# A change to a kernel

A Trainium2 kernel in raw Bass. Each change is traced through the code before it is run; then its result is given, and at the end why.

## The inputs

From the reference program:

~~~python
D_MODEL = 1024
BATCH = 1
SEQ = 256
DEPTH = 2
GRID_W = 64
CTX_LEN = 256
HEAD_DIM = 64
N_SLOTS = D_MODEL // HEAD_DIM
CONV_CH = D_MODEL // 2
CONV_W = 3
NA_HEADS = N_SLOTS // 2
NA_ROWS = 8
NA_COLS = 16
SWA_HEADS = N_SLOTS // 2
SWA_KV_HEADS = max(1, SWA_HEADS // 4)
SWA_WINDOW = 128
BLOCK = 128
DIFF_HEADS = N_SLOTS // 4
D_FF = 256 * math.ceil(8 * D_MODEL / 3 / 256)
N_EXPERTS = 8
TOP_K = 2
D_FF_EXPERT = D_FF // 2
ROPE_THETA = 10000.0
EPS = 1e-6
NEG = -1e30
N_EVEN = (DEPTH + 1) // 2
N_ODD = DEPTH // 2
NA_W = NA_HEADS * HEAD_DIM
EV_Q = 3 * CONV_CH + NA_W
EV_KV = 2 * NA_W
EV_OUT = CONV_CH + NA_W
C_Q = SWA_HEADS * HEAD_DIM
C_KV = SWA_KV_HEADS * HEAD_DIM
D_QK = DIFF_HEADS * 2 * HEAD_DIM
D_V = DIFF_HEADS * 2 * HEAD_DIM
OD_Q = C_Q + D_QK
OD_KV = 2 * C_KV + D_QK + D_V
OD_OUT = C_Q + D_V
DEPTH_2 = 1
A_HEAD_DIM = 64
A_HEADS_PER_GROUP = 4
A_GROUPS = ((128, 1), (512, 4), (2048, 16))
A_HEADS = A_HEADS_PER_GROUP * len(A_GROUPS)
B_HEADS = 8
B_NOPE = 64
def setup_inputs(seed=0):
    out = dict(first_inputs(seed))
    for name, value in second_inputs(seed + 1).items():
        if name != "x":
            out[name + "_2"] = value
    return out
def setup_inputs(seed=0):
    import zlib
    import numpy as np
    out = dict(_drawn_inputs(seed))
    spreads = {}
    factors = {'ev_q_g': 8.0,
     'ev_k_g': 8.0,
     'ev_rpb': 8.0,
     'od_cq_g': 8.0,
     'od_ck_g': 8.0,
     'od_sink': 8.0,
     'od_dq_g': 8.0,
     'od_dk_g': 5.448,
     'od_lam_q1': 3.032,
     'od_lam_k2': 5.406,
     'b_gate_2': 8.0,
     'mla_q_norm_2': 3.251,
     'od_subln_g': 3.112}
    for name, (base, spread) in spreads.items():
        noise = np.random.default_rng([zlib.crc32(name.encode()), seed]).standard_normal(out[name].shape)
        drawn = base * np.exp(spread * noise) if base else spread * noise
        out[name] = jnp.asarray(drawn.astype(out[name].dtype))
    for name, factor in factors.items():
        out[name] = (out[name] * factor).astype(out[name].dtype)
    return out
~~~

## The kernel

This version passes the check below. Parts that the changes do not touch are left out, as marked.

~~~python
import itertools
import math
from collections import Counter
from contextlib import ExitStack
import numpy as np
import concourse.bass as bass
from concourse import mybir
F32 = mybir.dt.float32
R32 = mybir.dt.float32r
U32 = mybir.dt.uint32
I32 = mybir.dt.int32
ALU = mybir.AluOpType
ACT = mybir.ActivationFunctionType
AX = mybir.AxisListType
D = 1024
# ... lines 16 to 18 left out
KT = D // 128
# ... lines 20 to 24 left out
SHAPES = {
# ... lines 26 to 41 left out
WEIGHTS = ("ada_w", "ev_w_in", "ev_w_out", "ffn_w1", "ffn_w3", "ffn_w2", "od_w_in", "od_w_out", "moe_w1", "moe_w3",
           "moe_w2", "w_in_2", "mla_w_uq_2", "mla_w_ukv_2", "w_o_a_2", "w_o_b_2", "w_out_2", "w_ff1_2", "w_ff2_2")
VECTORS = (("c", 8), ("c_ctx", 8), ("n1a", 8), ("n1b", 8), ("n2a", 8), ("n2b", 8), ("norm_mix_pre_2", 8),
           ("norm_mlp_pre_2", 8), ("ev_conv_w", 12), ("mla_q_norm_2", 4), ("mla_kv_norm_2", 2), ("od_subln_g", 1),
           ("ev_q_g", 1), ("ev_k_g", 1), ("ada_b", 96))
VROW = {name: sum(n for _, n in VECTORS[:i]) for i, (name, _) in enumerate(VECTORS)}
def vectors(inputs):
    x = {name: inputs[name] for name, _ in VECTORS if name in SHAPES}
    for name, key in (("n1a", "norm1_g"), ("n2a", "norm2_g")):
# ... lines 51 to 53 left out
    return np.ascontiguousarray(np.concatenate([np.asarray(x[name]).reshape(n, 128) for name, n in VECTORS]).T)
def constants():
# ... lines 56 to 73 left out
    col = np.arange(64)
    c0 = np.clip(col - 8, 0, 48)
# ... lines 76 to 81 left out
    masks = [dist <= 128]
# ... lines 83 to 94 left out
    def then_inc(self, sem, n):
        return self
# ... lines 97 to 128 left out
        self.at, self.now, self.sems, self.counting, self.by = {}, Counter(), {}, True, {}
    def did(self, name, *key, by=1):
        sem = SEM_OF.get(name, name)
        self.now[sem] += by
        if self.counting:
            assert (name, *key) not in self.at, (name, key)
            assert self.by.setdefault(sem, self.engine) == self.engine, (name, sem)
            self.at[name, *key] = sem, self.now[sem]
        assert self.at[name, *key] == (sem, self.now[sem]), (name, key)
        return self.sems.get(sem), by
# ... lines 139 to 141 left out
class Due:
    def __init__(self, book, past=()):
        self.book, self.past = book, dict(past)
    def __call__(self, *events):
        if self.book.counting:
            return []
        out = {}
        for event in events:
            sem, at = self.book.at[event]
            if self.past.get(sem, 0) < at:
                self.past[sem] = out[sem] = at
        return [(self.book.sems[sem], at) for sem, at in out.items()]
    def inner(self):
        return Due(self.book, self.past)
class Weight:
    def __init__(self, name, shape, at=None, turned=False):
        self.name, self.at, self.turned = name, [(0, n) for n in shape] if at is None else at, turned
    def __getitem__(self, idx):
        idx = idx if isinstance(idx, tuple) else (idx,)
        spans, out = list(self.at), []
        for span in spans:
            if isinstance(span, int):
                out.append(span)
                continue
            want, idx = (idx[0], idx[1:]) if idx else (slice(None), ())
            a, b = span
            if isinstance(want, int):
                out.append(a + want)
            else:
# ... lines 171 to 182 stand in the diff
class Packed:
    def __init__(self):
        self.start, self.size, self.blocks = {}, Counter(), {}
    def place(self, w):
        key = w.key()
# ... lines 188 to 194 stand in the diff
        return self.start[key]
def v3(x, k):
    if isinstance(x, tuple):
        return tuple(v3(y, k) for y in x)
    return x.rearrange("p (k n) -> p k n", k=k)
def sub(x, *idx):
    return tuple(y[idx] for y in x)
# ... lines 202 to 206 left out
def _build(nc, ctx, I, cst_d, scr_d, out_d, packed):
    W = {name: Weight(name, SHAPES[name]) for name in WEIGHTS}
    book = Book()
    did = book.did
    FIRST, LAST = 16512, 229344
    def cols(name, col, n, dt=F32, parts=128):
        assert FIRST + 4 * (col + n) <= LAST, (name, col + n)
        return nc.alloc_sbuf_tensor_at(name, [parts, n], dt, offset=FIRST + 4 * col)[:, :]
    class Region:
        def __init__(self, name, col):
            self.name, self.col, self.n = name, col, 0
        def __call__(self, n, dt=F32, parts=128):
            self.n += 1
            x = cols(f"{self.name}{self.n}_", self.col, n, dt, parts)
            self.col += -(-n // 8) * 8
            return x
        def pair(self, n):
            return self(n, R32), self(n, R32)
        def some(self, count, n):
            return [self(n) for _ in range(count)]
# ... lines 227 to 231 left out
    VT, MODT = E0(256), E0(128)
# ... lines 233 to 237 left out
    WORK = SLOT0 + 3 * 4096
    slot_raw, slot_lo, slot_hi, slot_sum = [], [], [], []
    def slot(col):
# ... lines 241 to 250 left out
    PS = [ctx.enter_context(nc.psum_tensor(f"ps{i}", [128, 512], F32))[:, :] for i in range(8)]
    LA = Region("in", WORK)
    QT3, KT3 = v3(LA.pair(2048), 4), v3(LA.pair(2048), 4)
    V = LA(2048)
    V3 = V.rearrange("p (t f) -> p t f", t=4)
    XSa = Region("xs", LA.col).some(2, 1024)
    YC = v3(LA.pair(2048), 4)
    BREV = LA.some(2, 2048)
    LB0 = LA.col
    AT4a = v3(LA.pair(4096), KT)
    TMa = LA.some(2, 512)
    GC, CUB = LA(1024), LA(516)
# ... lines 263 to 277 stand in the diff
    XSf, TMf = LF.some(2, 1024), LF.some(3, 512)
    LF.col = LF0
# ... lines 280 to 294 left out
    A3.col = A30
# ... lines 296 to 308 left out
    M.col = M0
# ... lines 310 to 316 left out
    S = Region("mix", WORK)
# ... lines 318 to 328 left out
    S.col = S0
# ... lines 330 to 338 left out
    S.col = S1
# ... lines 340 to 347 left out
    T.col = T0
# ... lines 349 to 351 left out
    class Tile:
# ... lines 353 to 357 left out
        def lo(self):
            return v3(slot_lo[self.slot][:, 0:self.k * self.n], self.k)
        def hi(self):
            return v3(slot_hi[self.slot][:, 0:self.k * self.n], self.k)
    TILES = []
    lent = {}
    place, bank_of, emptied = {}, {}, {}
    def bank(*key):
        return PS[bank_of[key]]
    def empties(key, *events):
        if book.counting:
            emptied.setdefault(key, []).extend(events)
    xs_d = [I["x"][0, 0:128, :], I["x"][0, 128:256, :], I["ctx"][0, 0:128, :], I["ctx"][0, 128:256, :]]
    def col(name, k=0):
# ... lines 372 to 376 left out
    MODS = [(0, 0, sh1, 0), (0, 1, sc1, 0), (0, 2, GBC, 2), (0, 3, sh2, 0), (0, 4, sc2, 0), (0, 5, GBC, 2),
# ... lines 378 to 399 left out
    NORM = {
        "a": dict(after="x", free=[],
                  xs=[V[:, 0:1024], V[:, 1024:2048]] + XSa, tm=TMa, out=AT4a, tiles=4, mod=[
            groups("n1a", sc1, sh1, 0), groups("n1a", sc1, sh1, 1)]),
        "f": dict(after=("o", 0), free=[("prod", "o", 0, 1, 3), ("res", ("o", 0), 1, 3)],
                  xs=XSf * 2, tm=TMf, out=AT4f, tiles=4, mod=[
            groups("n2a", sc2, sh2, 0), groups("n2a", sc2, sh2, 1)]),
        "o": dict(after=("ff2", 1), free=[("prod", "ff2", 1, 1, 3), ("res", ("ff2", 1), 1, 3)],
                  xs=XSo * 2, tm=TMo, out=AT4o, tiles=4, mod=[
            groups("n1b", sc1b, sh1b, 0), groups("n1b", sc1b, sh1b, 1)]),
        "s": dict(after="moe", free=[("moe_h", 0), ("moe_h", 1)],
                  xs=XSs, tm=TMs, out=AT2s, tiles=2, mod=[((lambda k: col("norm_mix_pre_2", k)), None, [("vt",)])]),
        "t": dict(after="mix", free=[("post", "mix", t, h) for t in range(2) for h in range(2)],
                  xs=XSt, tm=TMt, out=AT2t, tiles=2, mod=[((lambda k: col("norm_mlp_pre_2", k)), None, [("vt",)])]),
# ... lines 414 to 439 left out
    def hd_free(r, ex, c, name):
        i = (r * 8 + ex) * 3 + c - 2
        return [(name, i // 24, i // 3 % 8, i % 3)] if i >= 0 else []
    def next_tiles(at, *events):
        n = max([place[event] for event in events], default=0)
        while at["tile"] < len(TILES):
            i, t = at["tile"], TILES[at["tile"]]
            if t.gate != at["gate"] or t.slot not in at["slots"] or i >= n + at["sums" if t.sums else "ahead"] or (t.prev is not None and t.prev > n - 2):
                return
            at["tile"] += 1
            yield i, t
    def again(e, at, body):
        for s, n in at["due"](("flag",)):
            e.wait_ge(s, n)
        taken = e.value_load(FLG[0:1, 0:1], min_val=0, max_val=1)
        outer, before = at["due"], Counter(book.now)
# ... lines 456 to 459 left out
        with e.Else():
            for name, n in list(book.now.items()):
                if n > before[name]:
                    if before[name]:
                        e.wait_ge(book.sems.get(name), before[name])
                    e.sem_inc(book.sems.get(name), n - before[name])
    def normed(N, p):
        return [(f, N, p, k0) for k0 in range(0, KT, 2) for f in ("nhi", "nlo")]
# ... lines 468 to 475 left out
    class Unit:
        def __init__(self, qk, v, group, cols, first, last, n, pre, sink=None, diff=False, skew=False):
            self.qk, self.v, self.group, self.cols, self.first, self.last = qk, v, group, cols, first, last
            self.n, self.pre, self.sink, self.diff, self.skew = n, pre, sink, diff, skew
            self.total = sum(k[1] for k in qk[0][1])
# ... lines 481 to 487 stand in the diff
                    self.slot_of[i, x] = c % len(p)
                    self.held[i, x] = c - len(p)
# ... lines 490 to 495 left out
        def P(self, i, x):
            return self.p[self.slot_of[i, x]][:, 0:self.units[i].total]
# ... lines 498 to 503 stand in the diff
        return ("ptc_a" if i % 2 else "ptc_v", st, i)
    def p_free(st, i, x):
# ... lines 506 to 580 left out
    def mla_units():
# ... lines 582 to 589 left out
                out.append(Unit([(q, keys)], v, t, slice(h * 64, (h + 1) * 64), h == 0, h == 7, [t * 8 + h], pre))
# ... lines 591 to 597 stand in the diff
        "a3": dict(fresh=[("pv", "a2", 23), ("latl", 1, 1)], masks=[], out_free=[("gate", 3, 1)]),
# ... lines 599 to 613 stand in the diff
        state = dict(tile=0, due=due, gate="", sums=iter(()))
        open_slots, turn_of = [0, 1, 2] + slot_e, Counter()
        last_in, after_slot, holder = {}, {}, {}
        def done(name, *key):
            if book.counting:
                place[name, *key] = state["tile"]
            return did(name, *key)
        def use(src, k, n, gate=""):
            i = state["tile"]
            state["tile"] += 1
            if book.counting:
                s = min(open_slots, key=lambda s: last_in.get(s, s - 100))
                packed.place(src)
                TILES.append(Tile(src, k, n, s, last_in.get(s), gate))
                last_in[s] = i
            t = TILES[i]
            for s, n_ in state["due"](("hi", i), ("lo", i)):
                e.wait_ge(s, n_)
            return t, t.hi(), t.lo()
        def sums(p, jj):
# ... lines 634 to 637 left out
            if book.counting:
                src = W["ada_w"][l, :, o:o + 256].t()
                packed.place(src)
                s = min(open_slots, key=lambda s: last_in.get(s, s - 100))
# ... lines 642 to 650 stand in the diff
        def consumed(t, *event):
            t.done = event
# ... lines 653 to 659 stand in the diff
            turn_of[ring] += 1
            if book.counting:
                bank_of[key] = b
            for s, n in state["due"](*emptied.get(holder.get(b), ())):
                e.wait_ge(s, n)
            holder[b] = key
            return PS[b]
        def mm3(out, L, R, start, stop):
            (lh, ll), (rh, rl) = L, R
            e.matmul(out, ll, rh, start=start, stop=False)
            e.matmul(out, lh, rl, start=False, stop=False)
            return e.matmul(out, lh, rh, start=False, stop=stop)
# ... lines 672 to 674 left out
        def proj(key, x, nt, K, src, n, ready, ring="8", stop=True):
            bs = [take(ring, *key, t) for t in range(nt)]
            kc = 2048 // n
            for k0 in range(0, K, kc):
                m = min(kc, K - k0)
                tile, hi, lo = use(src[k0 * 128:(k0 + m) * 128, :], m, n)
# ... lines 681 to 688 left out
                if k0 + m < K or not stop:
                    p.then_inc(*done("part", *key, k0))
                    consumed(tile, "part", *key, k0)
                else:
                    consumed(tile, "prod", *key, nt - 1)
            return bs
        def feat(key, x, src, f0, m, ntok, ready, ring):
            tile, hi, lo = use(src[:, f0 * 128:(f0 + m) * 128], KT, m * 128)
            per = 512 // ntok
            for j in range(m):
                if j % per == 0:
                    b = take(ring, *key, j // per)
                o = (j % per) * ntok
                for k in range(KT):
                    for s, n in state["due"](*ready):
                        e.wait_ge(s, n)
                    p = mm3(b[:, o:o + ntok], sub((hi, lo), slice(None), k, slice(j * 128, (j + 1) * 128)),
                            sub(x, slice(None), k, slice(0, ntok)), k == 0, k == KT - 1)
# ... lines 707 to 712 stand in the diff
            if kh == 0:
                take(ring, "mod", p, hf)
            b = bank("mod", p, hf)
            tile, hi, lo = use(W["ada_w"][l, kh * 512:kh * 512 + 512, at:at + 512], 4, 512)
# ... lines 717 to 722 left out
            m.then_inc(*done("mod", p, hf, kh))
            consumed(tile, "mod", p, hf, kh)
        def mod_spread(p, hf, ring):
# ... lines 726 to 732 left out
            m.then_inc(*done("spread", p, hf))
        def norm_turn(N, p):
            w = NORM[N]
            for k0 in range(0, KT, 2):
                b = take("6", "nt", N, p, k0)
                for k in (k0, k0 + 1):
                    for t in range(2):
                        for s, n in state["due"](xn(N, 2 * p + t)):
                            e.wait_ge(s, n)
# ... lines 742 to 748 stand in the diff
                    sums(p, jj)
                if A.has(i):
                    u = A.units[i]
# ... lines 752 to 758 stand in the diff
                            if isinstance(kap, tuple):
                                m = mm3(b[:, at:at + kn], q, kap, True, not by_pe)
                            else:
                                m = e.matmul(b[:, at:at + kn], q, kap, start=True, stop=not by_pe)
                            if by_pe:
# ... lines 764 to 772 stand in the diff
                    for c in range(A.units[j].total // 128):
                        m = tr(b[:, c * 128:(c + 1) * 128], p[:, c * 128:(c + 1) * 128])
                    m.then_inc(*done("turn", st, j))
                j = i - A.lag - 1
                if A.has(j):
# ... lines 778 to 786 left out
                    m.then_inc(*done("pv", st, j))
                j = i - A.lag - 3
# ... lines 789 to 802 stand in the diff
                e.wait_ge(s, n_)
            for c in range(n):
                m = tr(b[:, c * 128:(c + 1) * 128], src[:, c * 128:(c + 1) * 128])
            m.then_inc(*done("ht", *key))
# ... lines 807 to 819 left out
        w_ev = W["ev_w_in"][0]
        proj(("l0", "q"), x4(AT4a), 4, KT, w_ev[:, 1536:2048], 512, rdy("a"))
# ... lines 822 to 835 stand in the diff
        for half in range(2):
            proj(("o", 0, half), y0, 4, KT, W["ev_w_out"][0][:, half * 512:half * 512 + 512], 512, r0, "6")
        for p in range(2):
            norm_turn("f", p)
# ... lines 840 to 846 stand in the diff
            for f0 in range(0, 11, 2):
# ... lines 848 to 859 left out
        for c0, w_, kind in ODD:
# ... lines 861 to 922 left out
        def hidden(r, ex, c):
            f0, fw = CH[c]
            bs = {nm: take("8", "h" + nm, r, ex, c) for nm in ("1", "3")}
            for k0 in (0, 4):
                for nm in ("1", "3"):
                    tile, hi, lo = use(W["moe_w" + nm][0, ex, k0 * 128:(k0 + 4) * 128, f0:f0 + fw], 4, fw,
# ... lines 929 to 955 left out
        def experts(r):
            gather(r, 0)
            for ex in range(8):
# ... lines 959 to 966 left out
                for k0 in range(0, 11, 2):
                    m_ = min(2, 11 - k0)
                    tile, hi, lo = use(W["moe_w2"][0, ex, k0 * 128:(k0 + m_) * 128, :], m_, D, "again" if r else "")
# ... lines 970 to 1001 left out
        for g, (c0, w_) in enumerate(((2304, 512), (2816, 288))):
# ... lines 1003 to 1034 left out
        for nm, x, k_, st in (("a", OAT, 2, "a2"), ("b", OBT, 4, "a3")):
# ... lines 1036 to 1053 left out
        for k0 in range(0, 32, 2):
            tile, hi, lo = use(W["w_ff2_2"][k0 * 128:(k0 + 2) * 128, :], 2, D)
# ... lines 1056 to 1068 left out
                consumed(tile, "prod", "mlp2", 1, 1)
    def scalar_program(e):
        at = dict(tile=0, due=Due(book), gate="", ahead=2, sums=2, slots={0, 1, 2, *slot_e})
        def due(*events):
            return at["due"](*events)
        def feed(*events):
            for i, t in next_tiles(at, *events):
                if t.sums:
                    continue
                for s, n in due((f"raw{t.slot}", i)):
                    e.wait_ge(s, n)
                e.activation(t.hi(), t.raw(), ACT.Copy).then_inc(*did("hi", i))
# ... lines 1081 to 1095 left out
        def norm_turned(N, p):
# ... lines 1097 to 1115 left out
            norm_hi(N, p, KT - 2)
        def high(name, key, dst, src, *events):
# ... lines 1118 to 1126 stand in the diff
                        feed(("score", st, i, x))
                        for s, n in due(("neg", st, i, x), *p_free(st, i, x), *A.fresh):
# ... lines 1129 to 1134 left out
                if A.has(j) and j % 2:
# ... lines 1136 to 1138 left out
                    e.activation(A.PT(j), bank("turn", st, j)[:, 0:A.units[j].total],
                                 ACT.Copy).then_inc(*did("ptc_a", st, j))
# ... lines 1141 to 1161 left out
                if A.has(j) and A.units[j].last:
                    g = A.units[j].group
                    _, nc_, dst, t0 = A.fin[g]
# ... lines 1165 to 1189 left out
        def head_squares(w, t):
            feed(("prod", "l0", w, t))
            c = (4 if w == "k" else 0) + t
            for s, n in due(("prod", "l0", w, t), *([("hrd", *l0_head(c - 2))] if c > 1 else normed_lo("a", 1))):
                e.wait_ge(s, n)
            e.activation(TMa[c % 2], bank("l0", w, t), ACT.Square).then_inc(*did("hsq", w, t))
        def head_hi(w, t, dst):
            feed(("ht", w, t))
            high("qhi", (w, t), dst[0][:, :, t * 128:(t + 1) * 128], v3(XQ[t], 4), ("qsc", w, t))
        for t in range(4):
            head_squares("q", t)
        for t in range(4):
            feed(("prod", "l0", "v", t))
            if t % 2:
                for s, n in due(("prod", "l0", "v", t), ("nt", "a", 0, 6)):
                    e.wait_ge(s, n)
                e.activation(V3[:, t, :], bank("l0", "v", t), ACT.Copy).then_inc(*did("v_a", "l0", t))
# ... lines 1207 to 1233 stand in the diff
        norm_square("f", 0)
        norm_square("f", 1)
# ... lines 1236 to 1263 left out
        for i, nm in enumerate(("od_cq_g", "od_ck_g", "od_dq_g", "od_dk_g")):
            e.dma_start(GAIN[:, i * 64:(i + 1) * 64], I[nm].broadcast_to([128, 64])).then_inc(*did("l1", "g", i, by=16))
        for i, nm in enumerate(("od_lam_q1", "od_lam_k1", "od_lam_q2", "od_lam_k2")):
# ... lines 1267 to 1292 left out
        for c0, w_, kind in ODD:
# ... lines 1294 to 1483 left out
        for nm in ("woa", "wob"):
# ... lines 1485 to 1520 left out
        for k0 in range(0, 30, 2):
            feed(("mlp2p", k0))
# ... lines 1523 to 1529 stand in the diff
            at["chain"] += 1
            return did("v", at["chain"])
# ... lines 1532 to 1542 stand in the diff
                    e.wait_ge(s, n)
                e.tensor_tensor(t.lo(), t.raw(), t.hi().bitcast(F32), ALU.subtract).then_inc(*did("lo", i))
        def pump(n):
            for _ in itertools.islice(at["begun"] or (), n):
                pass
        def summed(i, t):
            p, jj = t.sums
            gate, nv = MODS[p][3], vectors_of(p)
            for s, n in due((f"raw{t.slot}", i), ("cb",), *gm_free(p)):
                e.wait_ge(s, n)
            for c in range(2):
                for v in range(nv):
# ... lines 1555 to 1559 left out
                    if (c, v) == (1, nv - 1):
                        m.then_inc(*did("msum", p, jj))
                    elif v == nv - 1:
                        m.then_inc(*link())
# ... lines 1564 to 1574 left out
            else:
                x = MODT_OF[p].rearrange("p (k v) -> p k v", v=2)[:, :, 0:nv]
# ... lines 1577 to 1582 stand in the diff
                e.wait_ge(s, n)
            e.tensor_copy(G16[0:n_, :], bank("gt", p)[0:n_, 0:128]).then_inc(*did("gcp", p))
            empties(("gt", p), ("gcp", p))
        def low(name, key, dst, src, hi, *events):
            for s, n in due(*events):
                e.wait_ge(s, n)
            e.tensor_tensor(dst, src, hi.bitcast(F32), ALU.subtract).then_inc(*did(name, *key))
        def means(name, key, x, w_, *events):
            for s, n in due(*events):
                e.wait_ge(s, n)
            e.tensor_scalar(x, x, 1.0 / w_, EPS, ALU.mult, ALU.add).then_inc(*did(name, *key))
        def norm_scale(N, t):
            means("nms", (N, t), SS[:, t:t + 1], D, ("nsq", N, t))
            if t % 2 == 0:
                for s, n in due(("nrs", N, t), ("nsq", N, t)):
                    e.wait_ge(s, n)
                e.tensor_scalar(NORM[N]["xs"][t], h_t[t], SS[:, t:t + 1], None, ALU.mult).then_inc(*did("xn_v", N, t))
# ... lines 1600 to 1603 left out
        def norm_turned(N, p):
            w = NORM[N]
            sc, sh, gains = w["mod"][p]
            for k0 in range(0, KT, 2):
# ... lines 1608 to 1621 left out
                if k0:
# ... lines 1623 to 1628 stand in the diff
            e.scalar_tensor_tensor(out=s3, in0=s3, scalar=1.0, in1=VT[:, VROW[name]:VROW[name] + 8], op0=ALU.add,
# ... lines 1630 to 1637 left out
        def spread(p, hf):
# ... lines 1639 to 1641 left out
            e.tensor_copy(MODS[p][2][:, hf * 8:hf * 8 + 8], bank("spread", p, hf)[:, 0:8]).then_inc(*did("spr", p, hf))
# ... lines 1643 to 1648 left out
            e.tensor_reduce(ss, heads(sq[:, 0:nh * hd]), AX.X, ALU.add).then_inc(*did("hrd", *key))
# ... lines 1650 to 1664 left out
        def finished(st, u, j):
# ... lines 1666 to 1687 left out
            else:
# ... lines 1689 to 1715 left out
                e.tensor_tensor(v3(e12, 3), v3(e12, 3), four(m4), ALU.mult).then_inc(*link())
# ... lines 1717 to 1722 left out
                e.tensor_tensor(t3, v3(o0[:, 256:512], 4), wb(1), ALU.mult).then_inc(*link())
                for s, n in linked():
                    e.wait_ge(s, n)
                e.tensor_tensor(y3, y3, t3, ALU.add).then_inc(*link())
                for s, n in linked():
                    e.wait_ge(s, n)
                e.tensor_tensor(t3, v3(o1[:, 0:256], 4), wb(2), ALU.mult).then_inc(*link())
                for s, n in linked():
                    e.wait_ge(s, n)
# ... lines 1732 to 1740 stand in the diff
                        b = bank("score", st, i, x)
# ... lines 1742 to 1745 left out
                        for _, kn, mask in keys:
                            if mask is not None and not u.skew:
                                e.tensor_tensor(b[:, o:o + kn], b[:, o:o + kn], mask, ALU.add).then_inc(*link())
# ... lines 1749 to 1752 left out
                        e.tensor_reduce(neg, b[:, 0:u.total], AX.X, ALU.max).then_inc(*link())
# ... lines 1754 to 1760 left out
                    if u.diff:
# ... lines 1762 to 1764 left out
                        e.reciprocal(RD[:, r], DEN[:, r]).then_inc(*link())
# ... lines 1766 to 1768 left out
                        e.tensor_tensor(one, one, LM[:, 4:5], ALU.mult).then_inc(*link())
# ... lines 1770 to 1772 left out
                        e.tensor_scalar(p1, p1, one, None, ALU.mult).then_inc(*link())
                        for s, n in linked():
# ... lines 1775 to 1781 stand in the diff
                    for s, n in due(("turn", st, j), *([("pv", st, j - 2)] if j > 1 else []), *A.fresh):
                        e.wait_ge(s, n)
                    e.tensor_copy(A.PT(j), bank("turn", st, j)[:, 0:A.units[j].total]).then_inc(*did("ptc_v", st, j))
# ... lines 1785 to 1789 left out
                if A.has(j) and A.units[j].last:
                    g = A.units[j].group
                    _, nc_, dst, t0 = A.fin[g]
                    feed(("fin", st, g))
                    low("flo", (st, g), dst[1][:, 0:nc_, t0:t0 + 128], v3(bank("fin", st, g)[:, 0:nc_ * 128], nc_),
# ... lines 1795 to 1801 stand in the diff
                e.wait_ge(s, n)
# ... lines 1803 to 1824 left out
        def l0_turned(w, t, dst):
            feed(("ht", w, t))
            for s, n in due(("ht", w, t)):
                e.wait_ge(s, n)
            e.tensor_scalar(XQ[t], bank("ht", w, t), col("ev_q_g" if w == "q" else "ev_k_g"), 0.125 if w == "q" else 1.0,
                            ALU.mult, ALU.mult).then_inc(*did("qsc", w, t))
            empties(("ht", w, t), ("qsc", w, t))
            r = slice(t * 128, (t + 1) * 128)
            low("qlo", (w, t), dst[1][:, :, r], v3(XQ[t], 4), dst[0][:, :, r], ("qhi", w, t))
# ... lines 1834 to 1844 left out
        for t in range(4):
# ... lines 1846 to 1885 stand in the diff
            for t in range(4):
# ... lines 1887 to 2002 left out
        for c0, w_, kind in ODD:
# ... lines 2004 to 2365 left out
        at = dict(due=Due(book))
        due = at["due"]
# ... lines 2368 to 2374 left out
        def gate_rows(p):
            n_ = MODS[p][3]
            rows = scr_d["gates"][p, 0:n_ * D]
            for s, n in due(("gcp", p)):
                e.wait_ge(s, n)
            e.dma_start(rows.rearrange("(r c) -> r c", c=128), G16[0:8 * n_, :]).then_inc(*did("gw", p, by=16))
            for s, n in due(("gw", p), *row_free(p)):
                e.wait_ge(s, n)
            e.dma_start(MODS[p][2], rows.rearrange("(o n) -> o n", o=1).broadcast_to([128, n_ * D])).then_inc(
                *did("sprb", p, by=16))
# ... lines 2385 to 2473 left out
        at = dict(tile=0, due=Due(book), gate="")
# ... lines 2475 to 2484 left out
        load_tiles(place["prod", "l0", "q", 0] + 1)
# ... lines 2486 to 2503 left out
    book.engine = "tensor"
    tensor_program(Count())
    book.engine = "sync"
    sync_program(Count())
    book.engine = "scalar"
    scalar_program(Count())
    book.engine = "vector"
    vector_program(Count())
    book.engine = "gpsimd"
# ... lines 2513 to 2530 left out
def kernel(**inputs):
# ... lines 2532 to 2534 left out
    arrays, aps = {}, {}
    for name in SHAPES:
# ... lines 2537 to 2539 left out
        aps[name] = nc.dram_tensor(f"in_{name}", a.shape, mybir.dt.from_np(a.dtype), kind="ExternalInput").ap()
# ... lines 2541 to 2544 left out
    aps["vectors"] = nc.dram_tensor("in_vectors", arrays["in_vectors"].shape, F32, kind="ExternalInput").ap()
    scr_d = {"bias": nc.dram_tensor("bias_scratch", (120, 128), F32, kind="Internal").ap(),
             "gates": nc.dram_tensor("gate_scratch", (12, 2 * D), F32, kind="Internal").ap()}
# ... lines 2548 to 2553 left out
~~~

## The check

Each version is built for the chip and then run in the instruction-level simulator with its race detector on. The run must end, and the outputs must be finite and agree with the reference within bounds. A version can fail by a data race, a semaphore race, a deadlock, NaN or inf, wrong values, a read of memory that it has not written, or a refusal by the build. The simulator fills memory that was never written with NaN and refuses most reads of bytes that still belong to an earlier tile. The race detector takes semaphore waits and drains, with what follows from them, as order. Queue order serves between TensorE's matmuls and transposes, except in the row-tile case below; on another engine it does not order a compute instruction's write after an earlier compute instruction's read, whatever the distance. It also counts as data races, when nothing orders them, two engines on one PSUM bank and 32-partition quadrant, reads included; two matmuls from different row tiles of one tiling mode into one bank and quadrant; and two Pool instructions in which different Q7 cores both read or both write the same 16 partitions, the cores being counted from each operand's start partition. A wait on an engine's compute instruction covers its earlier compute instructions. Most reads of SBUF or PSUM bytes last written under another tensor's name are refused, padding included.

## Change 1, to the kernel above

~~~diff
--- before.py
+++ after.py
@@ -171,12 +171,18 @@
                 lo, hi, _ = want.indices(b - a)
                 out.append((a + lo, a + hi))
         return Weight(self.name, None, out, self.turned)
+    def columns(self, *spans):
+        return Weight(self.name, None, [*self.at[:-1], spans], self.turned)
     def t(self):
         return Weight(self.name, None, self.at, True)
     def key(self):
         return self.name, *self.at
     def of(self, arrays):
-        x = arrays[self.name][tuple(slice(*p) if isinstance(p, tuple) else p for p in self.at)]
+        x = arrays[self.name]
+        if isinstance(self.at[-1][0], tuple):
+            x = np.concatenate([x[..., slice(*span)] for span in self.at[-1]], -1)
+        at = [p for p in self.at if not (isinstance(p, tuple) and isinstance(p[0], tuple))]
+        x = x[tuple(slice(*p) if isinstance(p, tuple) else p for p in at)]
         x = x.T if self.turned else x
         k, n = x.shape[0] // 128, x.shape[1]
         return x.reshape(k, 128, n).transpose(1, 0, 2).reshape(-1)
@@ -188,7 +194,8 @@
         if key not in self.start:
             n = 1
             for p in w.at:
-                n *= p[1] - p[0] if isinstance(p, tuple) else 1
+                if isinstance(p, tuple):
+                    n *= sum(b - a for a, b in (p if isinstance(p[0], tuple) else (p,)))
             self.start[key] = self.size[w.name]
             self.size[w.name] += n
             self.blocks.setdefault(w.name, []).append(w)
@@ -263,15 +270,13 @@
     GROW = [GC[:, 0:512], GC[:, 512:1024]]
     TMa.append(GROW[0])
     RP = CUB[:, 0:128]
+    PTa = LA.some(2, 512)
     assert LA.col <= CB0
     XQ = [XSa[i // 2][:, (i % 2) * 512:(i % 2 + 1) * 512] for i in range(4)]
     slot_e = [slot(WORK + n) for n in (0, 4096, 14336, 18432, 22528)]
-    LB = Region("att", LB0)
-    YNT = v3(LB.pair(2048), 4)
-    Pa = LB.some(4, 512)
-    PTa = LB.some(2, 512)
-    YNa = LB.some(2, 512)
-    TMPa = LB.some(4, 512)
+    YNT, Pa = QT3, XQ
+    YNa = [BREV[0][:, t * 512:(t + 1) * 512] for t in range(2)]
+    TMPa = Region("att", LB0).some(4, 512)
     LF = Region("ffn", WORK)
     AT4f = v3(LF.pair(4096), KT)
     LF0 = LF.col
@@ -481,7 +486,7 @@
     class Heads:
         def __init__(self, units, lag, p, pt, fin):
             self.units, self.lag, self.p, self.pt, self.fin = units, lag, p, pt, fin
-            self.slot_of, self.held, self.sums, self.gates = {}, {}, {}, {}
+            self.slot_of, self.held, self.sums, self.gates, self.ring = {}, {}, {}, {}, "5"
             c = 0
             for i, u in enumerate(units):
                 for x in range(len(u.qk)):
@@ -498,6 +503,7 @@
         def PT(self, i):
             return self.pt[i % len(self.pt)][:, 0:self.units[i].total]
     HEADS = {}
+    SUMS = [(p, jj) for p in range(2, 12) for jj in range(4)]
     def prob(st, i):
         return ("pmix", st, i) if HEADS[st].units[i].diff else ("exp", st, i, 0)
     def turned(st, i):
@@ -591,7 +597,7 @@
         return out
     HEADS["a3"] = Heads(mla_units(), 3, Ps, PTs, {t: (YBs[t], 4, OBT, t * 128) for t in range(2)})
     over = {
-        "a0": dict(fresh=[("clo", 3)], masks=[], out_free=[("clo", 3)]),
+        "a0": dict(fresh=[("qhi", "k", 3), ("qlo", "k", 3)], masks=[], out_free=[]),
         "a1": dict(fresh=[("ht", "dk", 3), ("olo", "dk", 3), ("orot", "dk", 3)], masks=[("l1",)],
                    out_free=[("prod", "od", "dk", 3)]),
         "a2": dict(fresh=[("gate", 3, 1), *normed_lo("s", 0)], masks=[("msk2",)], out_free=[("gate", 3, 1)]),
@@ -599,15 +605,19 @@
     }
     for st, w in over.items():
         HEADS[st].fresh, HEADS[st].masks, HEADS[st].out_free = w["fresh"], w["masks"], w["out_free"]
-    for n, (p, jj) in enumerate((p, jj) for p in (2, 3, 4) for jj in range(4)):
-        HEADS["a0"].sums[1 + n * 9 // 4] = [(p, jj)]
-    HEADS["a0"].gates = {16: 2}
+    for n, (p, jj) in enumerate(SUMS[2:12]):
+        HEADS["a0"].sums[n * 3] = [(p, jj)]
+    HEADS["a0"].gates = {12: 2}
+    HEADS["a0"].ring = "4"
     for u in HEADS["a0"].units:
         u.n = [u.n]
     def fin_done(st, group):
         return [("fhi", st, group), ("flo", st, group)]
     CH = ((0, 512), (512, 512), (1024, 384))
-    CONV = ((512, "c"), (1024, "u"), (0, "g"))
+    CONV = dict(c=512, u=1024, g=0)
+    FEATS = [(nm, j) for j in range(4) for nm in "cug"]
+    FILLED = [16 + (i + 1) * 80 // 28 if i < 27 else 96 for i in range(40)]
+    CONV_AT = {f: min(i for i in range(-1, 40) if ([16] + FILLED)[i + 1] >= 8 * (n + 1)) for n, f in enumerate(FEATS)}
     ODD = ((0, 512, "cq"), (512, 512, "dq"), (1792, 512, "dv"), (1024, 256, "ckv"), (1280, 512, "dk"))
     def tensor_program(e):
         due = Due(book)
@@ -642,9 +652,9 @@
                 TILES.append(Tile(src, 2, 1024, s, last_in.get(s), ""))
                 TILES[i].sums, TILES[i].done = (p, jj), ("msum", p, jj)
                 last_in[s] = i
-        def gate_rows(p):
+        def gate_rows(p, ring="m"):
             n = 8 * MODS[p][3]
-            b = take("m", "gt", p)
+            b = take(ring, "gt", p)
             for s, n_ in state["due"](("gsum", p)):
                 e.wait_ge(s, n_)
             tr(b[0:n, 0:128], GM_OF[p][:, 0:n]).then_inc(*done("gt", p))
@@ -653,7 +663,7 @@
             for p, jj in itertools.islice(state["sums"], 1):
                 sums(p, jj)
         RINGS = {"8": range(8), "6": range(6), "5": range(5), "4": range(4), "7": (0, 1, 2, 3, 4, 6, 7), "o": (6, 7),
-                 "m": (5,), "y": (4, 5, 6, 7)}
+                 "m": (5,), "c": (4, 5), "y": (4, 5, 6, 7)}
         def take(ring, *key):
             r = RINGS[ring]
             b = r[turn_of[ring] % len(r)]
@@ -707,6 +717,26 @@
                 if j % per == per - 1 or j == m - 1:
                     p.then_inc(*done("prod", *key, j // per))
             consumed(tile, "prod", *key, (m - 1) // per)
+        def convolved():
+            w = W["ev_w_in"][0]
+            for f in range(0, 12, 2):
+                two = [(CONV[nm] + j * 128, CONV[nm] + j * 128 + 128) for nm, j in FEATS[f:f + 2]]
+                tile, hi, lo = use(w.columns(*two), KT, 256)
+                for i, key in enumerate(FEATS[f:f + 2]):
+                    b = take("c", "conv", *key)
+                    for k in range(KT):
+                        for s, n in state["due"](*normed("a", 0), *normed("a", 1)):
+                            e.wait_ge(s, n)
+                        m = mm3(b, sub((hi, lo), slice(None), k, slice(i * 128, i * 128 + 128)),
+                                sub(AT4a, slice(None), k), k == 0, k == KT - 1)
+                        if k == KT - 1:
+                            m.then_inc(*done("prod", "conv", *key))
+                            if i:
+                                consumed(tile, "prod", "conv", *key)
+                        yield
+        def advance(fill, n):
+            for _ in itertools.islice(fill, n):
+                pass
         def mod_product(p, hf, kh, ring="m"):
             l, part = MODS[p][:2]
             at = part * D + hf * 512
@@ -742,7 +772,7 @@
                         o = (k - k0) * 256 + t * 128
                         m = tr(b[:, o:o + 128], w["xs"][2 * p + t][:, k * 128:(k + 1) * 128])
                 m.then_inc(*done("nt", N, p, k0))
-        def attend(st):
+        def attend(st, fill=()):
             A = HEADS[st]
             for i in A.steps():
                 for p, jj in A.sums.get(i, ()):
@@ -752,7 +782,7 @@
                     for s, n in state["due"](*u.pre):
                         e.wait_ge(s, n)
                     for x, (q, keys) in enumerate(u.qk):
-                        b = take("5", "score", st, i, x)
+                        b = take(A.ring, "score", st, i, x)
                         at = 0
                         for kap, kn, mask in keys:
                             by_pe = mask is not None and u.skew
@@ -764,9 +794,10 @@
                                 m = e.matmul(b[:, at:at + kn], cst[:, REV:REV + 128], mask, start=False, stop=True)
                             at += kn
                         m.then_inc(*done("score", st, i, x))
+                advance(fill, FILLED[i] - (FILLED[i - 1] if i else 16))
                 j = i - A.lag
                 if A.has(j):
-                    b = take("5", "turn", st, j)
+                    b = take(A.ring, "turn", st, j)
                     for s, n in state["due"](prob(st, j)):
                         e.wait_ge(s, n)
                     p = A.P(j, 0)
@@ -789,14 +820,14 @@
                 if A.has(j) and A.units[j].last:
                     g = A.units[j].group
                     y, nc_ = A.fin[g][:2]
-                    b = take("5", "fin", st, g)
+                    b = take(A.ring, "fin", st, g)
                     for s, n in state["due"](("fy", st, g)):
                         e.wait_ge(s, n)
                     for c in range(nc_):
                         m = tr(b[:, c * 128:(c + 1) * 128], y[:, c * 128:(c + 1) * 128])
                     m.then_inc(*done("fin", st, g))
                 if i in A.gates:
-                    gate_rows(A.gates[i])
+                    gate_rows(A.gates[i], A.ring)
         def head_turn(key, src, n, ready, ring="8"):
             b = take(ring, "ht", *key)
             for s, n_ in state["due"](*ready):
@@ -822,14 +853,15 @@
         proj(("l0", "v"), x4(AT4a), 4, KT, w_ev[:, 2560:3072], 512, rdy("a"))
         for t in range(4):
             head_turn(("q", t), XQ[t], 4, [("hn", "q", t)])
+        state["sums"] = iter(SUMS[0:2])
         proj(("l0", "k"), x4(AT4a), 4, KT, w_ev[:, 2048:2560], 512, rdy("a"))
-        for jj in range(2):
-            for c0, nm in CONV:
-                feat(("conv", nm, jj), AT4a, w_ev[:, c0:c0 + 512], 2 * jj, 2, 512, normed("a", 0) + normed("a", 1), "8")
-                if jj == 0 and nm == "u":
-                    for t in range(4):
-                        head_turn(("k", t), XQ[t], 4, [("hn", "k", t)], "o")
-        attend("a0")
+        state["sums"] = iter(())
+        for t in range(4):
+            if t == 0:
+                fill = convolved()
+                advance(fill, 16)
+            head_turn(("k", t), XQ[t], 4, [("hn", "k", t)], "o")
+        attend("a0", fill)
         y0 = lambda k, t: sub(YC, slice(None), k, slice(t * 128, (t + 1) * 128)) if k < 4 else \
             sub(YNT, slice(None), k - 4, slice(t * 128, (t + 1) * 128))
         r0 = lambda t, k: [("chi", k), ("clo", k)] if k < 4 else fin_done("a0", t)
@@ -840,7 +872,7 @@
         if book.counting:
             open_slots.append(slot_f)
             lent[slot_f] = [("prod", "o", 0, 1, 3), ("res", ("o", 0), 1, 3)]
-        state["sums"] = iter([(p, jj) for p in (5, 6, 7, 8, 9, 10, 11) for jj in range(4)])
+        state["sums"] = iter(SUMS[12:])
         nf = normed("f", 0) + normed("f", 1)
         for blk in range(2):
             bs = slice(blk * 1408, (blk + 1) * 1408)
@@ -1118,9 +1150,11 @@
             for s, n in due(*events):
                 e.wait_ge(s, n)
             e.activation(dst, src, ACT.Copy).then_inc(*did(name, *key))
-        def attend(st):
+        def attend(st, fill=None):
             A = HEADS[st]
             for i in A.steps():
+                if fill:
+                    fill(i)
                 if A.has(i):
                     u = A.units[i]
                     for x in range(len(u.qk)):
@@ -1207,27 +1241,25 @@
                 empties(("l0", "v", t), ("v_a", "l0", t))
         for t in range(4):
             head_hi("q", t, QT3)
-        for t in range(4):
-            head_squares("k", t)
-        for jj in range(2):
-            for _, nm in CONV[0:2]:
-                feed(("prod", "conv", nm, jj, 1))
-            if jj == 0:
-                for t in range(4):
-                    head_hi("k", t, KT3)
-            for j in (2 * jj, 2 * jj + 1):
-                feed(("prod", "conv", "u", jj, j % 2))
-                for s, n in due(("prod", "conv", "c", jj, j % 2), *([("cu", j - 2)] if j > 1 else [])):
-                    e.wait_ge(s, n)
-                e.activation(GC[:, (j % 2) * 512:(j % 2 + 1) * 512], bank("conv", "c", jj, j % 2),
-                             ACT.Copy).then_inc(*did("cg", j))
-                empties(("conv", "c", jj, j % 2), ("cg", j))
-                feed(("prod", "conv", "g", jj, j % 2))
-                high("chi", (j,), YC[0][:, j, :], TMa[j % 3], ("cv", j))
         for s, n in due(("d_cb",)):
             e.wait_ge(s, n)
         e.activation(CB, CB, ACT.Silu).then_inc(*did("cb"))
-        attend("a0")
+        for t in range(4):
+            head_squares("k", t)
+        for t in range(4):
+            head_hi("k", t, KT3)
+        def convolved(i):
+            for j in range(4):
+                if i == CONV_AT["c", j] + 1:
+                    feed(("prod", "conv", "c", j))
+                    for s, n in due(("prod", "conv", "c", j), *([("cu", j - 2)] if j > 1 else [("spread", 1, 1)])):
+                        e.wait_ge(s, n)
+                    e.activation(GC[:, (j % 2) * 512:(j % 2 + 1) * 512], bank("conv", "c", j), ACT.Copy).then_inc(*did("cg", j))
+                    empties(("conv", "c", j), ("cg", j))
+                if i == CONV_AT["g", j] + 2:
+                    feed(("prod", "conv", "g", j))
+                    high("chi", (j,), YC[0][:, j, :], TMa[j % 3], ("cv", j))
+        attend("a0", convolved)
         for half in range(2):
             for t in range(4):
                 feed(("prod", "o", 0, half, t))
@@ -1523,7 +1555,7 @@
         for half in range(2):
             post_square("mlp", lambda half, t: ("mlp2", t, half), half, JK, 16, ("prod", "mlp2", 1, 1))
     def vector_program(e):
-        at = dict(tile=0, due=Due(book), gate="", chain=0, ahead=2, sums=0, slots={0, 1, 2, *slot_e}, begun=None)
+        at = dict(tile=0, due=Due(book), gate="", chain=0, ahead=2, sums=0, slots={0, 1, 2, *slot_e}, begun=None, sum=0)
         def due(*events):
             return at["due"](*events)
         def link():
@@ -1532,11 +1564,13 @@
         def linked():
             return due(("v", at["chain"]))
         def feed(*events):
+            n = max([place[event] for event in events], default=0)
+            pump(9 if at["sum"] <= n - 2 else 1)
             for i, t in next_tiles(at, *events):
                 if t.sums:
                     pump(9)
-                    at["begun"] = summed(i, t)
-                    if at["sums"]:
+                    at["begun"], at["sum"] = summed(i, t), i
+                    if i <= n - 2:
                         pump(9)
                     continue
                 for s, n in due(("hi", i)):
@@ -1577,6 +1611,7 @@
                 b3 = bias.rearrange("p (k o) -> p k o", o=1).broadcast_to([128, 8, nv])
             e.tensor_tensor(x, x, b3, ALU.add).then_inc(*did("gsum" if gate else "spr", p))
         def gate_rows(p):
+            pump(9)
             n_ = 8 * MODS[p][3]
             feed(("gt", p))
             for s, n in due(("gt", p), *([("gw", past_gate(p))] if past_gate(p) else [])):
@@ -1623,6 +1658,7 @@
                     norm_lo(N, p, k0 - 2)
             norm_lo(N, p, KT - 2)
         def gain(name, sc, v, *ps):
+            pump(9)
             s3 = sc.rearrange("p (k v) -> p k v", v=2)[:, :, v]
             for s, n in due(("vt",), *[x for p in ps for x in spr(p)]):
                 e.wait_ge(s, n)
@@ -1732,9 +1768,11 @@
                 e.tensor_tensor(y3, y3, t3, ALU.add).then_inc(*did("fy", st, g))
                 empties(("o", st, (t, 0)), ("fy", st, g))
                 empties(("o", st, (t, 1)), ("fy", st, g))
-        def attend(st):
+        def attend(st, fill=None):
             A = HEADS[st]
             for i in A.steps():
+                if fill:
+                    fill(i)
                 if A.has(i):
                     u = A.units[i]
                     for x, (_, keys) in enumerate(u.qk):
@@ -1775,7 +1813,6 @@
                             e.wait_ge(s, n)
                         e.scalar_tensor_tensor(out=p0, in0=p0, scalar=RD[:, u.n[0]:u.n[0] + 1], in1=p1, op0=ALU.mult,
                                                op1=ALU.subtract).then_inc(*did("pmix", st, i))
-                pump(2)
                 j = i - A.lag
                 if A.has(j) and j % 2 == 0:
                     feed(("turn", st, j))
@@ -1795,7 +1832,6 @@
                         dst[0][:, 0:nc_, t0:t0 + 128], ("fhi", st, g))
                     empties(("fin", st, g), ("flo", st, g))
                 if i in A.gates:
-                    pump(9)
                     gate_rows(A.gates[i])
         def gated(stage, half, t, bk, g, tmp, *events):
             for s, n in due(*events):
@@ -1846,40 +1882,39 @@
             l0_norm("k", t)
         CU3 = CUB.rearrange("p (s t) -> p s t", s=2)
         two = lambda x: x.rearrange("p (s t) -> p s t", s=2)
-        for jj in range(2):
-            for _, nm in CONV[0:2]:
-                feed(("prod", "conv", nm, jj, 1))
-            if jj == 0:
-                for t in range(4):
-                    l0_turned("k", t, KT3)
-            for j in (2 * jj, 2 * jj + 1):
-                g = GC[:, (j % 2) * 512:(j % 2 + 1) * 512]
-                taps = [VT[:, VROW["ev_conv_w"] + 4 * i + j:VROW["ev_conv_w"] + 4 * i + j + 1] for i in range(3)]
-                cv = TMa[j % 3]
-                feed(("prod", "conv", "u", jj, j % 2))
-                for s, n in due(("cg", j), ("prod", "conv", "u", jj, j % 2), ("z_cu",),
-                                *([("cw", j - 1)] if j else [])):
-                    e.wait_ge(s, n)
-                e.tensor_tensor(CU3[:, :, 1:257], two(g), two(bank("conv", "u", jj, j % 2)), ALU.mult).then_inc(*did("cu", j))
-                empties(("conv", "u", jj, j % 2), ("cu", j))
-                for s, n in due(("cu", j), *([("clo", j - 3)] if j > 2 else [("hrd", "k", 3)])):
-                    e.wait_ge(s, n)
-                e.tensor_scalar(two(cv), CU3[:, :, 0:256], taps[0], None, ALU.mult).then_inc(*link())
-                for s, n in linked():
-                    e.wait_ge(s, n)
-                e.scalar_tensor_tensor(out=two(cv), in0=CU3[:, :, 1:257], scalar=taps[1], in1=two(cv), op0=ALU.mult,
-                                       op1=ALU.add).then_inc(*link())
-                for s, n in linked():
-                    e.wait_ge(s, n)
-                e.scalar_tensor_tensor(out=two(cv), in0=CU3[:, :, 2:258], scalar=taps[2], in1=two(cv), op0=ALU.mult,
-                                       op1=ALU.add).then_inc(*did("cw", j))
-                feed(("prod", "conv", "g", jj, j % 2))
-                for s, n in due(("cw", j), ("prod", "conv", "g", jj, j % 2)):
-                    e.wait_ge(s, n)
-                e.tensor_tensor(cv, cv, bank("conv", "g", jj, j % 2), ALU.mult).then_inc(*did("cv", j))
-                empties(("conv", "g", jj, j % 2), ("cv", j))
-                low("clo", (j,), YC[1][:, j, :], cv, YC[0][:, j, :], ("chi", j))
-        attend("a0")
+        for t in range(4):
+            l0_turned("k", t, KT3)
+        def convolved(i):
+            for j in range(4):
+                g, cv = GC[:, (j % 2) * 512:(j % 2 + 1) * 512], TMa[j % 3]
+                if i == CONV_AT["u", j] + 1:
+                    taps = [VT[:, VROW["ev_conv_w"] + 4 * m + j:VROW["ev_conv_w"] + 4 * m + j + 1] for m in range(3)]
+                    feed(("prod", "conv", "u", j))
+                    for s, n in due(("cg", j), ("prod", "conv", "u", j), ("z_cu",), *([("cw", j - 1)] if j else [])):
+                        e.wait_ge(s, n)
+                    e.tensor_tensor(CU3[:, :, 1:257], two(g), two(bank("conv", "u", j)), ALU.mult).then_inc(*did("cu", j))
+                    empties(("conv", "u", j), ("cu", j))
+                    for s, n in due(("cu", j), *([("clo", j - 3)] if j > 2 else [("hrd", "k", 3)])):
+                        e.wait_ge(s, n)
+                    e.tensor_scalar(two(cv), CU3[:, :, 0:256], taps[0], None, ALU.mult).then_inc(*link())
+                    for s, n in linked():
+                        e.wait_ge(s, n)
+                    e.scalar_tensor_tensor(out=two(cv), in0=CU3[:, :, 1:257], scalar=taps[1], in1=two(cv), op0=ALU.mult,
+                                           op1=ALU.add).then_inc(*link())
+                    for s, n in linked():
+                        e.wait_ge(s, n)
+                    e.scalar_tensor_tensor(out=two(cv), in0=CU3[:, :, 2:258], scalar=taps[2], in1=two(cv), op0=ALU.mult,
+                                           op1=ALU.add).then_inc(*did("cw", j))
+                if i == CONV_AT["g", j] + 1:
+                    feed(("prod", "conv", "g", j))
+                    for s, n in due(("cw", j), ("prod", "conv", "g", j)):
+                        e.wait_ge(s, n)
+                    e.tensor_tensor(cv, cv, bank("conv", "g", j), ALU.mult).then_inc(*did("cv", j))
+                    empties(("conv", "g", j), ("cv", j))
+                if i == CONV_AT["g", j] + 3:
+                    feed(("prod", "conv", "g", j))
+                    low("clo", (j,), YC[1][:, j, :], cv, YC[0][:, j, :], ("chi", j))
+        attend("a0", convolved)
         pump(9)
         at["sums"] = 2
         for half in range(2):
~~~

### Trace

1. Hunks in order.
   - `Weight.columns`, `of`, `Packed`: a column index made of several spans.
   - Buffers: `PTa` joins region `in` after `CUB`; `YNT = QT3`, `Pa = XQ`, `YNa` in `BREV[0]`, `TMPa` at `LB0`.
   - `Heads.ring`, `SUMS`, `a0` `fresh`/`out_free`, sums and gates, `FEATS`, `FILLED`, `CONV_AT`.
   - Tensor: ring "c" = banks 4, 5; `convolved` generator; `advance` in `attend`; score/turn/fin/gt use `A.ring`; new order around the k heads.
   - Scalar: `cb` earlier; convolution copies moved to `convolved(i)`.
   - Vector: pump policy in `feed`, `gate_rows` and `gain`; `pump(2)` gone; convolution moved into `attend`.

2. `columns`. `W["ev_w_in"][0]` has `at` = [0, (0,1024), (0,n)]; the new one ends in a tuple of two spans. `of` concatenates to 256 columns, drops that entry, then indexes `[0, 0:1024]`, giving 1024 x 256. `place` adds 1024 * 256, from `sum(b - a ...)`. A tile is `KT`=8 by 256 = 2048 columns, as in the other uses (512 x 4). The key stays hashable. Closed.

3. `YNT = QT3`. Does a `fhi`/`flo` write hit queries still to be read? It writes `[:, 0:nc_, t0:t0+128]`, one token tile, after `fin`, which follows `fy` and the group's last `pv`. PE issues that group's scores earlier, and a wait on an engine's compute instruction covers its earlier compute ones. Later groups should read other token columns; the unit builder (506 to 580) is left out. `AT4f` starts at `WORK` and covers these bytes, but stage "f" has `free=[("prod","o",0,1,3), ...]`, after the last reader. The tensor name is unchanged, so name tracking is content.

4. `Pa = XQ`. The last readers of `XQ` before attention are the k transposes, then `qhi`/`qlo` after `qsc`. The new `fresh=[("qhi","k",3),("qlo","k",3)]` is in exp's `due(... *A.fresh)`. `qsc` overwrote `XQ[t]` only after `ht`. This closes.

5. `TMPa` at `LB0` lies on `AT4a`, which the convolution now reads through step 27. Does attention write it in that time? No printed a0 line names it; four tiles of 512 fit the four-tile residual after the "o" products, where PE has passed the convolution. The using lines are left out.

6. `YNa` in `BREV[0][:, 0:1024]`. If `BREV` holds the reversed bias by query tile, eight heads of 256 each, `YNa[0]` covers the bias of heads 0 and 1 for tile 0. `YNa[0]` is written only after group 0's last `pv`, with both those scores already issued. That holds if group 0 comes first; the layout and `finished` are left out, so this remains the least covered access.

7. `PTa`. From `WORK`: pairs of 2048 twice (8192), V to 10240, `XSa` 12288, `YC` 16384, `BREV` 20480, `AT4a` 28672, `TMa` 29696, `GC` 30720, `CUB` 31240, `PTa` 32264. `assert LA.col <= CB0` guards it; `CB0` is not printed.

8. Convolution timing. `FILLED` = 18, 21, 24 ... 93 at i=26, 96 at 27, constant afterwards, so no negative count reaches `islice`. Features 0 and 1 finish in the first 16 pulls: `CONV_AT` = -1. g0 needs 24: 2. c1 needs 32: 5. u1 40: 8. g1 48: 11. g3 96: 27. ACT copies c0 at `fill(0)`, vector makes cu(0) at `fill(0)`; cv(0) at 3, chi at 4, clo at 5. The last clo is at 30, inside 32 or more steps. `FILLED[i]` needs i below 40: 32 units plus lag 3 plus 3 ends near 37; the printed `("pv","a2",23)` indicates 24 units there.

9. Banks 4 and 5. g0 retakes bank 4 at PE step 0 and waits `cg` 0, on ACT before exp 0. c1 retakes 5 after cu(0). u1 (pull 33) waits cv(0), vector step 3; g1 (pull 41) waits `cg` 1, ACT `fill(6)`; c2 waits cu(1), vector `fill(9)`. Every such event needs PE only up to an earlier step, since u and c consumers run at `CONV_AT + 1`. No cycle.

10. Ring "4". Per step it takes score and turn, plus occasional fin or gt. Score i+1 reuses the bank of score i-1 and waits exp(i-1), which needs neg(i-1) and the turn that frees P, done several steps before. A fin or gt shifts the rotation by one; gt is emptied by `gcp` at vector step 12, before later takes need it. `holder` and `emptied` carry the waits, so no bank conflict arises with pv's 6 and 7.

11. `GC` and `cv`. `TMa[2]` is `GC[:, 0:512]`, also g of j=2; cv(2) is written after `cu` 2. `cg(j)` waits `cu(j-2)`; for j below 2 it waits `("spread",1,1)`, covering the earlier `GROW` use. cv(3) in `TMa[0]` waits clo(0), which itself followed chi(0). The first cv waits `("hrd","k",3)`. `CUB` reuse waits `cw` of j-1. Orders hold.

12. Tile casting. Between score i and score i+1 PE uses at most one convolution tile and one sums tile; both scalar and vector look two ahead for ordinary tiles. With three slots tile n+1 has prev n-2, which passes `t.prev > n - 2`. Does a load wait for a `msum` never pumped? `feed` runs `pump(9)` whenever `at["sum"] <= n - 2`, the same bound under which the successor tile is cast, so the sum finishes first. Removing `pump(2)` loses nothing.

13. Early sums. (2,0) and (2,1) enter the k projection; `summed` waits `cb`, which ACT now does before `head_squares("k")`. The vector side handles a sums tile only once placed (`sums=0`), so the q turns whose `qsc` ACT needs are not behind it, as far as the printed order shows. `SUMS[2:12]` falls at steps 0 to 27, `SUMS[12:]` starts at p=5. Gate 2 at step 12 needs (2,3), tile of step 3, finished when the sum of step 6 begins. Closed.

14. Forecast. No printed line yields a fault. The riskiest access is `YNa` over the bias in `BREV[0]`, ordered by the wait on `pv` but with its layout unseen; next comes the unseen use of `TMPa`. The version is expected to pass.

Verdict before the run: it passes the check (chance of passing: 73 in 100).

### Result

The version failed with a data race.

~~~text
RaceCondition: Single-core race (core 0)
WRITE(in6__80) without proper synchronization with prior op READ(xs1__78) which is PE instruction #542, but this WRITE is only synchronized with PE instructions through #532.
Prior Instruction I-913 :  PE Matmult wait:S[s_att_a]>=1 out=[dt.float32@ps0_set:[[512, 128], [1, 128]]] in=[dt.float32@keep1__49_set:[[808, 128], [1, 128]], dt.float32@xs1__78_set:[[1024, 128], [1, 128]]] start_tensor_calc=True stop_tensor_calc=True is_transpose=True tile_size=(128, 128) tile_position=(0, 0) 
Current Instruction I-13464 : ACT Activation wait:S[s_conv_v]>=3 out=[dt.float32r@in6__80_set:[[2048, 128], [1, 512]]] in=[dt.float32@in12__86_set:[[512, 128], [1, 512]], 0, 1, 0] func=ActivationFunctionType.Copy  update:S[s_conv_a]++1
~~~

## Trying a fix

The WRITE is ACT's `chi` 0: `in6` is `YC[0]`, `in12` is `TMa[0]`, and `s_conv_v` 3 counts cu, cw and cv of j=0. The prior READ is PE #542, an attention transpose of probabilities in `xs1`; ACT is ordered only behind PE #532. `XSa` is made by a second Region at `LA.col`, which leaves `LA.col` in place, so `YC[0]` covers exactly `XSa`, columns 10240 to 12288 of WORK. `Pa = XQ` therefore lies under all four `YC[0]` blocks, while `chi` now runs inside attention. Step 7 of the trace wrongly adds those columns. All four `chi` writes must follow the last turn. Four results can wait without new space: `TMa` holds three and `GROW[1]` is free after `cu` 3. Moving `Pa` would need 2048 columns below the unprinted `CB0`.

~~~diff
--- before.py
+++ after.py
@@ -278,4 +278,5 @@
     YNa = [BREV[0][:, t * 512:(t + 1) * 512] for t in range(2)]
     TMPa = Region("att", LB0).some(4, 512)
+    CVa = [*TMa, GROW[1]]
     LF = Region("ffn", WORK)
     AT4f = v3(LF.pair(4096), KT)
@@ -1257,8 +1258,7 @@
                     e.activation(GC[:, (j % 2) * 512:(j % 2 + 1) * 512], bank("conv", "c", j), ACT.Copy).then_inc(*did("cg", j))
                     empties(("conv", "c", j), ("cg", j))
-                if i == CONV_AT["g", j] + 2:
-                    feed(("prod", "conv", "g", j))
-                    high("chi", (j,), YC[0][:, j, :], TMa[j % 3], ("cv", j))
         attend("a0", convolved)
+        for j in range(4):
+            high("chi", (j,), YC[0][:, j, :], CVa[j], ("cv", j), ("turn", "a0", len(HEADS["a0"].units) - 1))
         for half in range(2):
             for t in range(4):
@@ -1887,5 +1887,5 @@
         def convolved(i):
             for j in range(4):
-                g, cv = GC[:, (j % 2) * 512:(j % 2 + 1) * 512], TMa[j % 3]
+                g, cv = GC[:, (j % 2) * 512:(j % 2 + 1) * 512], CVa[j]
                 if i == CONV_AT["u", j] + 1:
                     taps = [VT[:, VROW["ev_conv_w"] + 4 * m + j:VROW["ev_conv_w"] + 4 * m + j + 1] for m in range(3)]
@@ -1895,5 +1895,5 @@
                     e.tensor_tensor(CU3[:, :, 1:257], two(g), two(bank("conv", "u", j)), ALU.mult).then_inc(*did("cu", j))
                     empties(("conv", "u", j), ("cu", j))
-                    for s, n in due(("cu", j), *([("clo", j - 3)] if j > 2 else [("hrd", "k", 3)])):
+                    for s, n in due(("cu", j), ("hrd", "k", 3)):
                         e.wait_ge(s, n)
                     e.tensor_scalar(two(cv), CU3[:, :, 0:256], taps[0], None, ALU.mult).then_inc(*link())
@@ -1912,8 +1912,7 @@
                     e.tensor_tensor(cv, cv, bank("conv", "g", j), ALU.mult).then_inc(*did("cv", j))
                     empties(("conv", "g", j), ("cv", j))
-                if i == CONV_AT["g", j] + 3:
-                    feed(("prod", "conv", "g", j))
-                    low("clo", (j,), YC[1][:, j, :], cv, YC[0][:, j, :], ("chi", j))
         attend("a0", convolved)
+        for j in range(4):
+            low("clo", (j,), YC[1][:, j, :], CVa[j], YC[0][:, j, :], ("chi", j))
         pump(9)
         at["sums"] = 2
~~~

The wait on the last turn orders every `chi` after all PE reads of `XQ`. Each j keeps its own result buffer, and `cv` 3 is written only after `cu` 3 has read that half of `GC`. The output products already wait for `chi` and `clo`, so no cycle arises, and no column is added. Left-out uses of `GC` or `TMa` during attention, the bias layout under `YNa` and the use of `TMPa` remain the risks that the first fault may have hidden. Chance of passing: 72 in 100.

The patched version deadlocked.

~~~text
DeadlockException: Deadlock detected!
simulate(): machine quiescent with 44 timeline(s) still parked — deadlock:
  core 0 I-1017: parked on DeviceAcquire { device: Engine { engine: PE, component: WAIT_STAGE }, role: OTHER, parts: DeviceParts { mask: 65535, mode: 0 } }
  core 0 I-1017: parked on SemWait { wait: SyncWait { sync_type: semaphore, id: 139, ant_name: Some("s_att_a"), wait_mode: sem_ge_imm, wait_value: Some(9), wait_reg: None }, receive_overhead_ns: 29 }
  core 0 I-1018: parked on DeviceAcquire { device: Engine { engine: PE, component: WAIT_STAGE }, role: OTHER, parts: DeviceParts { mask: 65535, mode: 0 } }
  core 0 I-1019: parked on DeviceAcquire { device: Engine { engine: PE, component: WAIT_STAGE }, role: OTHER, parts: DeviceParts { mask: 65535, mode: 0 } }
[cut]
~~~

### A second try, on top of the first

The first fault is gone: the run passes the old race, and a deadlock behind it shows. PE I-1017 waits for `s_att_a` 9, likely the turned copy of unit 3. The convolution tile of u1 and g1 is taken at step 5 and consumed at pull 48, step 11. The sums tile of step 6 raises `state["tile"]` to that tile's index plus 2. `feed` of score 6 then takes the open tile for finished (`t.prev > n - 2` is false) and makes ACT wait for the c2, u2 tile in the same slot before exp 6. That load needs PE step 11, so a circle closes. Trace step 12 missed it; steps 12, 18 and 24 repeat it. `place` must not count sums tiles beyond an open convolution tile; mending `done` covers all four.

~~~diff
--- before.py
+++ after.py
@@ -623,10 +623,10 @@
     def tensor_program(e):
         due = Due(book)
-        state = dict(tile=0, due=due, gate="", sums=iter(()))
+        state = dict(tile=0, due=due, gate="", sums=iter(()), open=0)
         open_slots, turn_of = [0, 1, 2] + slot_e, Counter()
         last_in, after_slot, holder = {}, {}, {}
         def done(name, *key):
             if book.counting:
-                place[name, *key] = state["tile"]
+                place[name, *key] = state["open"] or state["tile"]
             return did(name, *key)
         def use(src, k, n, gate=""):
@@ -724,4 +724,5 @@
                 two = [(CONV[nm] + j * 128, CONV[nm] + j * 128 + 128) for nm, j in FEATS[f:f + 2]]
                 tile, hi, lo = use(w.columns(*two), KT, 256)
+                state["open"] = state["tile"]
                 for i, key in enumerate(FEATS[f:f + 2]):
                     b = take("c", "conv", *key)
@@ -735,4 +736,5 @@
                             if i:
                                 consumed(tile, "prod", "conv", *key)
+                                state["open"] = 0
                         yield
         def advance(fill, n):
~~~

While a convolution tile is open, every event's place stops just after it, so no `feed` waits for that tile's slot. All tiles PE has to use stay below the place; only sums lie beyond, and gate 2 needs only the sum of step 3, which is begun once the u1, g1 tile opens. The risk lies in the left-out loader, which may read `place`, and in a later fault such as `YNa` over the bias or the early use of `GC`. Chance of passing: 70 in 100.

The patched version passed the check.

The run confirms both cures together: the race and the circular wait are gone; no hunk was tested alone, nor was the patched version run on a chip. The second cause assumes three open slots and a lag of 3, which left-out lines set, and a left-out loader that waits for the slot's last reader; the printed part of the message names only waits of PE. The patch gives up the overlap of all `chi` and `clo` writes with attention. The first try's "All four `chi` writes must follow the last turn" asks for more than the race does: each slice needs only the last turn that reads its own slot, and only one slot is read by the very last. Sums can begin later while a convolution tile is open.

## Why change 1 failed

The race is decided by address overlap without an ordering wait; that comes from the code and the message. Before the change `Pa` lay in `LB`, and `XQ` was finished with before `cv` 0.

The deadlock is decided by what `t.prev > n - 2` takes for granted: that when a tile has been taken, PE is done with the one before it. In the earlier kernel the convolution tile was consumed inside `feat` before another was taken. The generator leaves one open across several steps while `sums` takes further tiles.

A chip would be harmed by the first fault: by the code, later exponentials overwrite `chi` slices before the output projection reads them (not run).

The trace in hindsight. Step 7 went wrong: "10240, `XSa` 12288, `YC` 16384". It assumed that `XSa` advanced `LA`. The printed line builds a separate `Region` at `LA.col`, so `YC` ends at 14336 and the sum ends at 30216, not 32264.

With that, step 4's "This closes" for `Pa = XQ` fails. It checked the `qhi`, `qlo` and `ht` users of `XQ` and never asked what else owns those bytes. Step 8 even had the needed time, chi at 4, inside attention. Asking there whether the destination of `chi` is still a live probability slot would have shown the race.

Step 12 went wrong too. It counted the tiles that PE takes between two scores, but not how long a convolution tile stays in use, and it asked only about a missing `msum`. By step 8's own `FILLED`, the u1, g1 tile is open from step 5 to 11, across the sums tiles of steps 6 and 9. Step 9's "No cycle" covers the banks alone. Step 14's "No printed line yields a fault" was false: the `XSa`, `YC` and `Pa` lines, with the `chi` step, yield the race.

To carry over. When a change gives a buffer a new use by aliasing it, compute the addresses from the code, those of regions built at another region's current column included, and check each tensor that shares those bytes for reads and writes that fall into the new lifetime without a wait that orders them. When it spreads the use of a tile over several steps, check every rule that reads "taken" as "the one before is finished".
